# A change to a kernel

A Trainium2 kernel in raw Bass. Each change is traced through the code before it is run; then its result is given, and at the end why.

## The inputs

From the reference program:

~~~python
D_MODEL = 1024
BATCH = 1
SEQ = 256
DEPTH = 2
HEAD_DIM = 64
A_HEADS = 8
A_KV = 2
B_HEADS = 8
B_KV = 2
C_HEADS = 16
D_FF = 2816
GRID_W = 64
Q_BLOCK = 128
WINDOW = 128
NA_KH = 8
NA_KW = 16
ROPE_THETA = 10000.0
EPS = 1e-6
EVEN_IN = (A_HEADS + 2 * A_KV + B_HEADS + 2 * B_KV) * HEAD_DIM
EVEN_OUT = (A_HEADS + B_HEADS) * HEAD_DIM
ODD_IN = 3 * C_HEADS * HEAD_DIM
ODD_OUT = C_HEADS * HEAD_DIM
NEG_INF = -1e30
DEPTH_2 = 1
N_META = 16
BLK = 128
META_BLK = BLK
MLA_HEADS = 6
MLA_Q_RANK = 256
MLA_KV_RANK = 128
MLA_NOPE = 64
MLA_ROPE = 32
MLA_V = 64
DIFF_HEADS = 4
DIFF_QK = 32
DIFF_V = 2 * DIFF_QK
SWA_HEADS = 6
SWA_KV_HEADS = 2
SWA_HD = 64
REL_BUCKETS = 32
REL_MAX_DIST = 128
N_BIAS_HEADS = DIFF_HEADS + SWA_HEADS
D_FF_2 = -(-(8 * D_MODEL) // (3 * 256)) * 256
NEG_INF_2 = -1e30
D_IN = sum(IN_WIDTHS)
IN_OFFSETS = tuple(sum(IN_WIDTHS[:i + 1]) for i in range(len(IN_WIDTHS) - 1))
D_MIX = MLA_HEADS * MLA_V + DIFF_HEADS * DIFF_V + SWA_HEADS * SWA_HD
def setup_inputs(seed=0):
    out = dict(first_inputs(seed))
    for name, value in second_inputs(seed + 1).items():
        if name != "x":
            out[name + "_2"] = value
    return out
def setup_inputs(seed=0):
    import zlib
    import numpy as np
    out = dict(_drawn_inputs(seed))
    spreads = {}
    factors = {'a_q_norm': 5.744,
     'a_k_norm': 6.304,
     'b_sink': 8.0,
     'c_rel_bias': 2.761,
     'attn_norm_2': 3.943,
     'mla_q_norm_2': 8.0,
     'mla_kv_norm_2': 8.0,
     'diff_lambda_2': 64.0,
     'diff_subln_2': 39.177,
     'swa_sinks_2': 43.236,
     'ffn_norm_2': 4.041,
     'final_norm_2': 8.119}
    for name, (base, spread) in spreads.items():
        noise = np.random.default_rng([zlib.crc32(name.encode()), seed]).standard_normal(out[name].shape)
        drawn = base * np.exp(spread * noise) if base else spread * noise
        out[name] = __import__('jax').numpy.asarray(drawn.astype(out[name].dtype))
    for name, factor in factors.items():
        out[name] = (out[name] * factor).astype(out[name].dtype)
    return out
~~~

## The kernel

This version passes the check below. Parts that the changes do not touch are left out, as marked.

~~~python
import math
from contextlib import ExitStack
import numpy as np
import concourse.bass as bass
from concourse import mybir
F32 = mybir.dt.float32
F32R = mybir.dt.float32r
ACT = mybir.ActivationFunctionType
ALU = mybir.AluOpType
AX = mybir.AxisListType
P = 128
D = 1024
SEQ = 256
TT = SEQ // P
KT = D // P
FF = 2816
FT = FF // P
# ... lines 18 to 22 left out
GRID_W = 64
ROWS = SEQ // GRID_W
KH, KW = 8, 16
META = 16
KEYS2 = SEQ + META
KEY_AT = (0, P + META)
META_AT = P
SEEN = (P + META, KEYS2)
# ... lines 31 to 33 left out
N_BIAS = 10
REACH = KEYS2 - 1
NB_DIST = REACH + SEQ + 1
# ... lines 37 to 54 left out
M_DK, M_DV, M_SK, M_SV, M_CKV, M_KR, M_KRR, M_TMP1, M_TMP2, M_V, M_SQ, M_ROT = (
    0, 256, 512, 640, 768, 896, 928, 1056, 1088, 1120, 1504, 1632)
MWORK = 2144
MROWS = 64
# ... lines 59 to 108 left out
def constants():
    parts = constant_parts()
# ... lines 111 to 115 left out
    return (np.concatenate(list(parts.values()) + turned_tables() + latent_tables(), 1).astype(np.float32), onehot.astype(np.float32))
# ... lines 117 to 160 left out
N_PB = 4
ALL_UNITS = EVEN_U + ODD_U + SECOND_U
SECOND_PAIRS = [SECOND_U[i:i + 2] for i in range(0, len(SECOND_U), 2)]
# ... lines 164 to 196 left out
        out += [2 * 416 if kind == "second" and 6 <= i < 10 else BLK for i in range(n)]
    return out
def build(nc, a, out):
    ctx = ExitStack()
    with ctx:
        def sb(name, shape, dt=F32):
            return ctx.enter_context(nc.sbuf_tensor("sb_" + name, shape, dt))
        def sem(name):
            return ctx.enter_context(nc.semaphore(name))
# ... lines 206 to 213 stand in the diff
        work = sb("work", [P, TT, WORK])
        mwork = sb("mwork", [P, MWORK])
        qt = sb("qt", [P, 11, SEQ])
        kt = sb("kt", [P, 10, KEYS2])
        prob = sb("prob", [P, N_PB, TT, KEYS2])
        prob_t = sb("prob_t", [P, 2, 3 * SEQ])
        bias_t = sb("bias_t", [P, N_BT, TT, KEYS2])
        const = sb("const", [P, N_CONST])
        small = sb("small", [P, 640])
        ones = sb("ones", [P, P])[:, :]
        gain_rows = sb("gain_rows", [9 * KT, P])[:, :]
        gain_t = sb("gain_t", [P, 10 * KT])[:, :]
        row6 = sb("row6", [P, SEQ])[:, :]
# ... lines 227 to 230 left out
        axial = sb("axial", [P, 2, TT, HD])
        head_gain = sb("head_gain", [P, 2 * HD])
# ... lines 233 to 237 left out
        dist_dram = nc.dram_tensor("dist_dram", [N_BIAS, 2, NB_DIST], F32, kind="Internal").ap()
        near_dram = nc.dram_tensor("near_dram", [16, GRID_W, 2 * ROWS - 1, GRID_W], F32, kind="Internal").ap()
        far_dram = nc.dram_tensor("far_dram", [N_BIAS, SEQ, KEYS2], F32, kind="Internal").ap()
        gu = ctx.enter_context(nc.psum_tensor("gu", [P, 2, 2, 512], F32))
# ... lines 242 to 268 left out
        def out_pair(kind, pair):
# ... lines 270 to 274 left out
            return act_t[:, at, :]
# ... lines 276 to 327 left out
        proj_ready, head_sums, head_rstd, prep_done = sem("proj_ready"), sem("head_sums"), sem("head_rstd"), sem("prep_done")
        meta_ready, job_done, job_copied = sem("meta_ready"), sem("job_done"), sem("job_copied")
        meta_exchanged = sem("meta_exchanged")
# ... lines 331 to 361 left out
        MIX = {
# ... lines 363 to 384 left out
        def _(sp):
            def load(n, slot, src, width):
# ... lines 387 to 389 left out
                sp.dma_start(dst, src).then_inc(loaded[slot], 16)
            def ffn_loads(n0, gate, up, down):
# ... lines 392 to 397 left out
                def rows(n, slot, f):
                    src = down[bass.ds(f * P, P), :].rearrange("p (k c) -> p k c", k=1)
                    load(n, slot % RING, src, (1, D))
                columns(n0, n0, 0)
                first = 0
                if n0 == 0:
# ... lines 404 to 407 left out
                    first = 1
                with sp.Fori(first, FT // 2 - 2) as i:
# ... lines 410 to 480 left out
        def _(pool):
# ... lines 482 to 486 left out
            def sum_inner_squares():
                acc = sq_acc[:, 1, :]
                pool.wait_ge(inner_squares, 2)
                chain(nc.gpsimd.tensor_tensor(acc, inner_sq[:, 0, :], inner_sq[:, 1, :], ALU.add))
                pool.wait_ge(inner_squares, 3)
                chain(nc.gpsimd.tensor_tensor(acc, acc, inner_sq[:, 2, :], ALU.add))
                pool.wait_ge(inner_squares, 4)
                chain(nc.gpsimd.tensor_tensor(acc, acc, inner_sq[:, 3, :], ALU.add))
                nc.gpsimd.tensor_tensor(acc[:, 0:SEQ], acc[:, 0:SEQ], acc[:, SEQ:2 * SEQ], ALU.add).then_inc(inner_added, 1)
            def power(dst, src, rows=P):
                return nc.gpsimd.tensor_tensor(dst, src, minus_half[0:rows, :].broadcast_to([rows, src.shape[1]]), ALU.pow)
            def norm_rstd(j):
                i, c = INDEX[j], RSTD_COL[j]
                if j == 0:
                    pool.wait_ge(row_squares, TT)
                    chain(nc.gpsimd.tensor_scalar(mean_sq[:, c:c + TT], sq_sum[:, c:c + TT], 1.0 / D, EPS, ALU.mult, ALU.add))
# ... lines 503 to 507 left out
                if j == 7:
# ... lines 509 to 513 left out
                    chain(nc.gpsimd.tensor_scalar(m7, m7, 1.0, EPS, ALU.mult, ALU.add))
# ... lines 515 to 518 left out
            def rows_rstd(done, count, rows, c, sem_out):
                pool.wait_ge(done, count)
                chain(nc.gpsimd.tensor_scalar(mean_sq[0:rows, c:c + 1], sq_sum[0:rows, c:c + 1], 1.0 / D, EPS, ALU.mult, ALU.add))
                power(rstd[0:rows, c:c + 1], mean_sq[0:rows, c:c + 1], rows).then_inc(sem_out, 1)
            def head_norm(count, c0, c1, width, rows=P):
                pool.wait_ge(head_sums, count)
                chain(nc.gpsimd.tensor_scalar(hmean[0:rows, c0:c1], hsum[0:rows, c0:c1], 1.0 / width, EPS, ALU.mult, ALU.add))
                nc.gpsimd.tensor_tensor(hrstd[0:rows, c0:c1], hmean[0:rows, c0:c1],
                                        minus_half[0:rows, :].broadcast_to([rows, c1 - c0]), ALU.pow).then_inc(head_rstd, 1)
            def scale_latents():
# ... lines 529 to 538 left out
                v = mwork[0:MROWS, M_CKV:M_CKV + P]
                nc.gpsimd.tensor_scalar(v, v, hrstd[0:MROWS, 4:5], None, ALU.mult).then_inc(latent_scaled, 1)
            def rope_key(v, cos, sin, tmp1, tmp2, outs, rows):
# ... lines 542 to 545 left out
                return nc.gpsimd.tensor_tensor(outs.rearrange("p (r c) -> p r c", r=4), both(tmp1), both(tmp2), ALU.add)
# ... lines 547 to 565 left out
            def axial_keys():
                pool.wait_ge(tables_ready, 1)
                pool.wait_ge(prep_done, 1)
                pool.wait_ge(proj_ready, 2)
                pool.wait_ge(head_rstd, 1)
                parts = lambda z: z.rearrange("p (h a c) -> p h a c", h=2, a=2)
                for t in range(TT):
# ... lines 573 to 576 left out
                    for c1, c2 in ((0, 16), (16, 0)):
                        ins = nc.gpsimd.tensor_tensor(parts(t2)[:, :, :, c1:c1 + 16], parts(v)[:, :, :, c2:c2 + 16], sn[:, :, :, c1:c1 + 16], ALU.mult)
                    chain(ins)
                    chain(nc.gpsimd.tensor_tensor(t1, t1, t2, ALU.add))
# ... lines 581 to 585 left out
            def query_scales():
# ... lines 587 to 589 left out
                for pair in range(4):
# ... lines 591 to 595 left out
                    chain(nc.gpsimd.tensor_scalar(m, m, 1.0 / HD, EPS, ALU.mult, ALU.add))
                    chain(power(m, m))
                    nc.gpsimd.tensor_tensor(per_token(hrstd), per_token(hmean), both(r_scale), ALU.mult).then_inc(head_rstd, 1)
            def expand_biases():
# ... lines 600 to 602 left out
                for at, key, n in ((KEY_AT[0], 0, P), (KEY_AT[1], P, P), (META_AT, -META, META)):
                    table_at = 0 if at == META_AT else NB_DIST
                    src = bass.AP(dist_dram.tensor, table_at + REACH + key, [[2 * NB_DIST, N_BIAS], [-1, SEQ], [1, n]])
                    pool.dma_start(far_dram[:, :, at:at + n], src).then_inc(expanded, 16)
            def near_table():
                pool.wait_ge(x_updated, 4 * INDEX[2] + 4)
                n_rows = 2 * ROWS - 1
                for r in range(n_rows):
                    src = bass.AP(a["c_rel_bias"].tensor, (KH - ROWS + r) * 31 + KW - 1, [[15 * 31, 16], [-1, GRID_W], [1, GRID_W]])
                    pool.dma_start(near_dram[:, :, r, :], src).then_inc(near_gathered, 16)
                pool.wait_ge(near_gathered, 16 * n_rows)
                halves_of = [near_rows[GRID_W * i:GRID_W * (i + 1)].rearrange("p h r c -> p h (r c)") for i in range(2)]
                for g in range(2):
# ... lines 616 to 623 left out
                    for r in range(0, 4 * n_rows, 2):
                        nc.gpsimd.tensor_tensor(rows[:, r:r + 2], rows[:, r:r + 2], mask, ALU.add).then_inc(near_masked, 1)
# ... lines 626 to 632 left out
            def load_constants():
                pool.dma_start(const[:, P:], a["const"][:, P:N_CONST]).then_inc(consts_loaded, 16)
                for dst, src in [(k_gain, a["a_k_norm"][0]), (sub_gain, a["diff_subln_2"][0]),
                                 (sinks[:, 0:8], a["b_sink"][0]), (sinks[:, 8:14], a["swa_sinks_2"][0]),
                                 (lam_in, a["diff_lambda_2"][0].rearrange("a b -> (a b)"))]:
                    pool.dma_start(dst, src[None, :].broadcast_to([P, src.shape[0]])).then_inc(consts_loaded, 16)
                for dst, src in [(meta_x[0:META, :], a["meta_tokens_2"]), (onehot[:, 0:NB_DIST], a["onehot"][:, 0:NB_DIST]),
                                 (far_mask, a["onehot"][0:N_BIAS, NB_DIST:]), (onehot[:, NB_DIST:], a["rel_bias_2"])]:
                    pool.dma_start(dst, src).then_inc(consts_loaded, 16)
                g = a["mla_q_norm_2"][0].rearrange("(k z c) -> k z c", c=1, z=P)
                for dst, src in [(cq_gain_col[:, 0:1], g[0]), (cq_gain_col[:, 1:2], g[1]),
                                 (ckv_gain_col, a["mla_kv_norm_2"][0].rearrange("(z c) -> z c", c=1))]:
                    pool.dma_start(dst, src).then_inc(consts_loaded, 16)
# ... lines 646 to 664 left out
            def load_biases(b0, n):
                pool.wait_ge(expanded, 16 * 3)
                pool.wait_ge(near_stored, 64)
                for b in range(b0, b0 + n):
                    if b >= N_BT:
                        pool.wait_ge(max_ready, LAST_OF_BIAS[b - N_BT] + 1)
                    for i in range(2):
                        if b < 16:
                            dst = bias_t[GRID_W * i:GRID_W * (i + 1), b % N_BT, :, 0:SEQ]
                            src = bass.AP(near_dram.tensor, (b * GRID_W * (2 * ROWS - 1) + ROWS - 1 - i) * GRID_W,
                                          [[(2 * ROWS - 1) * GRID_W, GRID_W], [-2 * GRID_W, TT], [1, SEQ]])
                        else:
                            dst = bias_t[:, b % N_BT, i, 0:SEEN[i]]
                            head = b - 16 if b < 16 + DIFF_H else DIFF_H + SWA_ORDER[b - 16 - DIFF_H]
                            src = far_dram[head, i * P:(i + 1) * P, 0:SEEN[i]]
                        pool.dma_start(dst, src).then_inc(bias_loaded[b % N_BT], 16)
# ... lines 681 to 683 left out
            for step in PLAN:
# ... lines 685 to 709 left out
                if step[0] == "mix" and step[2] == "second":
# ... lines 711 to 713 left out
                    head_norm(8, 4, 5, 128, MROWS)
# ... lines 715 to 722 left out
            chain(nc.gpsimd.tensor_scalar(mean_sq[:, c + 1:c + 2], last_means[:, 0:1], last_means[:, 1:2], EPS, ALU.add, ALU.add))
            power(rstd[:, c + 1:c + 2], mean_sq[:, c + 1:c + 2]).then_inc(out_rstd, 1)
        @block.scalar
        def _(act):
            def split_hi(n, slot, loads, w=BLK, first=False):
                act.wait_ge(loaded[slot], 16 * loads)
                if not first:
# ... lines 730 to 734 left out
            def norm(j):
# ... lines 736 to 744 left out
                for b in range(4):
                    act.wait_ge(x_updated, 4 * i + b + 1)
                    for k in (2 * b, 2 * b + 1):
                        nc.scalar.activation(act_t[:, k, 0:SEQ], x[:, k, :], ACT.Copy, scale=gain_t[:, g + k:g + k + 1]).then_inc(h_hi, 1)
# ... lines 749 to 762 left out
            def meta_to_hi():
                act.wait_ge(meta_turned, 1)
                src = y[:, 2, 0:KT * META].rearrange("p (k c) -> p k c", k=KT)
                for d in range(2):
                    ins = nc.scalar.activation(meta_v[:, :, d, d, :], src, ACT.Copy)
# ... lines 768 to 818 left out
                        def split(c):
                            split_hi(base + c, (n0 + 3 * b + c) % RING, i + loads_of(n0 + 3 * b + c))
# ... lines 821 to 861 left out
            def copy_probs(un):
                act.wait_ge(probs_turned, un.t + 1)
                if un.u >= SECOND_U[0].u:
                    first = un if un.diff or un.t % 2 == 0 else ALL_UNITS[un.u - 1]
                    act.wait_ge(pv_done, first.t)
# ... lines 867 to 902 left out
            def latent_copy(step):
# ... lines 904 to 921 left out
                else:
                    ins = nc.scalar.activation(mwork[0:MROWS, M_V:M_V + MLA_H * HD], bank[0:MROWS, 0:MLA_H * HD], ACT.Copy)
                ins.then_inc(latent_copied, 1)
            def exchange(c0, w, src):
                nc.scalar.activation(mwork[32:MROWS, c0:c0 + w], src[0:32, :], ACT.Copy)
                return nc.scalar.activation(mwork[0:32, c0:c0 + w], src[32:MROWS, :], ACT.Copy)
            def second_mix(n0):
                t0 = RSTD_COL[7]
                over_rms = [rstd[:, t0 + t:t0 + t + 1] for t in range(TT)]
                used = MIX["second"][4]
                def split(m):
                    split_any(n0 + AHEAD + m)
# ... lines 934 to 936 left out
                exchange(M_DK, 512, y[:, 1, :]).then_inc(meta_exchanged, 1)
# ... lines 938 to 940 left out
                ins.then_inc(proj_ready, 1)
# ... lines 942 to 948 left out
                    nc.scalar.activation(kt[:, c, :], y[:, 2 + c, 0:KEYS2], ACT.Copy).then_inc(k_copied, 1)
                split(6)
                for un in SECOND_PAIRS[0]:
                    exp(un)
                split(7)
                for j, pair in enumerate(SECOND_PAIRS):
                    if j:
                        for un in SECOND_PAIRS[j - 1]:
                            if un.t is not None:
                                finish_unit(un)
                    if j == 1:
# ... lines 960 to 975 stand in the diff
                    if j < 4:
                        split(8 + 2 * j)
                    for step in {4: (0, 1, 2), 5: (7, 8), 6: (10, 11, 12)}.get(j, ()):
                        latent_copy(step)
                    if j == 4:
                        split(15)
                    if pair[0].diff:
                        copy_probs(pair[1])
                    else:
# ... lines 985 to 992 left out
                    if j == 1:
                        act.wait_ge(proj_ready, used + 2)
# ... lines 995 to 998 left out
                        act.wait_ge(meta_ready, 2)
                        nc.scalar.activation(mwork[0:MROWS, M_SQ:M_SQ + P], mwork[0:MROWS, M_CKV:M_CKV + P], ACT.Square,
                                             accum_out=hsum[0:MROWS, 4:5]).then_inc(head_sums, 1)
                    if j < 3:
                        split(9 + 2 * j)
                    for step in {4: (3, 5), 5: (9,)}.get(j, ()):
# ... lines 1005 to 1009 left out
            def even_mix(n0):
# ... lines 1011 to 1019 left out
                ins.then_inc(proj_ready, 1)
# ... lines 1021 to 1029 left out
                ins.then_inc(proj_ready, 1)
# ... lines 1031 to 1038 left out
                def split(c):
                    split_any(n0 + AHEAD + 4 + c)
# ... lines 1041 to 1047 left out
                act.wait_ge(proj_ready, 2)
# ... lines 1049 to 1073 left out
            def mix(kind, n0):
# ... lines 1075 to 1084 left out
                for j, (c0, w) in enumerate(groups):
# ... lines 1086 to 1094 left out
                    ins.then_inc(proj_ready, 1)
# ... lines 1096 to 1108 left out
            for at, src in ((6, a["final_norm"]), (7, a["ffn_norm_2"][0]), (8, a["attn_norm_2"][0])):
                act.dma_start(gain_rows[KT * at:KT * (at + 1), :], src.rearrange("(k p) -> k p", p=P)).then_inc(gains_loaded, 16)
# ... lines 1111 to 1127 left out
        def _(dve):
# ... lines 1129 to 1149 left out
            def to_x(version, b, scale):
# ... lines 1151 to 1153 left out
                else:
# ... lines 1155 to 1158 left out
                    src = mixed({2: "even", 5: "odd", 7: "second"}.get(version, "ffn"), b)
                    if version == 7 and b == 0:
                        dve.wait_ge(x_scaled, 2)
                    ins = nc.vector.scalar_tensor_tensor(out=x_bank(b), in0=src, scalar=scale, in1=x_bank(b), op0=ALU.mult, op1=ALU.add)
                ins.then_inc(x_updated, 1)
            def to_lo(j, b):
                i, g = INDEX[j], GAIN_COL[j]
                for k in (2 * b, 2 * b + 1):
                    dve.wait_ge(h_hi, 8 * i + k + 1)
                    nc.vector.scalar_tensor_tensor(out=act_t[:, k, SEQ:], in0=x[:, k, :], scalar=gain_t[:, g + k:g + k + 1],
                                                   in1=act_t[:, k, 0:SEQ].bitcast(F32), op0=ALU.mult, op1=ALU.subtract).then_inc(h_split, 1)
# ... lines 1170 to 1190 left out
            def add_squares(j):
                i, acc = INDEX[j], sq_acc[:, 0, :]
                dve.wait_ge(squares, 4 * i - 2)
                chain(nc.vector.tensor_tensor(acc, x_sq[:, 0, :], x_sq[:, 1, :], ALU.add))
                dve.wait_ge(squares, 4 * i - 1)
                chain(nc.vector.tensor_tensor(acc, acc, x_sq[:, 2, :], ALU.add))
                dve.wait_ge(squares, 4 * i)
                chain(nc.vector.tensor_tensor(acc, acc, x_sq[:, 3, :], ALU.add))
                nc.vector.tensor_tensor(acc[:, 0:SEQ], acc[:, 0:SEQ], acc[:, SEQ:2 * SEQ], ALU.add).then_inc(sums_added, 1)
            def mean_of(j):
                dve.wait_ge(sums_made, INDEX[j])
                c = RSTD_COL[j]
                if j == 7:
                    c6 = RSTD_COL[INNER]
                    nc.vector.tensor_scalar(mean_sq[:, c6:c6 + TT], y[:, 0, 0:TT], 1.0 / D, EPS, ALU.mult, ALU.add)
                    ins = nc.vector.tensor_scalar(mean_sq[:, c:c + TT], y[:, 0, TT:2 * TT], 1.0 / D, None, ALU.mult)
                else:
                    ins = nc.vector.tensor_scalar(mean_sq[:, c:c + TT], y[:, 0, 0:TT], 1.0 / D, EPS, ALU.mult, ALU.add)
# ... lines 1209 to 1221 left out
            def meta_to_lo():
                dve.wait_ge(meta_hi, 1)
                src = y[:, 2, 0:KT * META].rearrange("p (k c) -> p k c", k=KT)
                for d in range(2):
                    ins = nc.vector.tensor_tensor(meta_v[:, :, d, 1 - d, :], src, meta_v[:, :, d, d, :].bitcast(F32), ALU.subtract)
# ... lines 1227 to 1240 left out
            def add_half(tile, b, w):
                dve.wait_ge(half_copied, tile * 2 + (w + 1))
                nc.vector.tensor_tensor(sums[:, b, w, :], gu[:, b, w, 0:SEQ], halves[:, b, w, :], ALU.add).then_inc(gu_summed, 1)
# ... lines 1244 to 1246 left out
            def gate(tile, b):
                dve.wait_ge(tanh_done, tile + 1)
                nc.vector.scalar_tensor_tensor(out=gated[:, b, :], in0=tanhs[:, b, :], scalar=1.0, in1=sums[:, b, 0, :],
                                               op0=ALU.add, op1=ALU.mult).then_inc(gated_ready, 1)
# ... lines 1251 to 1303 left out
            def rope(v, cos, sin, half, outs, tmp1, tmp2):
# ... lines 1305 to 1312 left out
                for i in range(tiles):
                    for o in outs:
                        ins = nc.vector.tensor_tensor(o[:, i], tmp1[:, i], tmp2[:, i], ALU.add)
# ... lines 1316 to 1318 left out
            def head_sums_of(c0, n, s0):
                sums_v = hsum[:, s0:s0 + TT * n].rearrange("p (t h) -> p t h", t=TT)
                nc.vector.tensor_reduce(sums_v, heads_of(c0, n), AX.X, ALU.add).then_inc(head_sums, 1)
# ... lines 1322 to 1327 left out
            def even_groups(n0):
                def split(i):
                    split_any(n0 + AHEAD + i)
# ... lines 1331 to 1338 left out
                def turn_query(c):
# ... lines 1340 to 1348 left out
                    nc.vector.tensor_tensor(qt[:, (c + 4) % 8, :], work[:, 0, E_Q1:E_Q1 + SEQ], work[:, 0, E_Q2:E_Q2 + SEQ],
                                            ALU.add).then_inc(q_ready, 1)
# ... lines 1351 to 1353 left out
                dve.wait_ge(proj_ready, 1)
# ... lines 1355 to 1396 left out
            def turn_rot(i):
# ... lines 1398 to 1403 left out
                nc.vector.tensor_tensor(qt[0:rows, 8 + i, :], tmp[:, 0:SEQ], tmp[:, SEQ:], ALU.add).then_inc(rot_copied, 1)
            def copy_second_probs(j):
                first, un = SECOND_PAIRS[j]
                if un.diff:
                    return
                dve.wait_ge(probs_turned, un.t + 1)
                dve.wait_ge(pv_done, first.t)
                nc.vector.tensor_copy(prob_t[:, un.t % 2, 0:2 * SEQ], y[:, turn_bank(un), :]).then_inc(probs_t_ready, 1)
            def second_mix(n0):
                def split(m):
                    split_any(n0 + AHEAD + m)
                def add_metas(i):
                    dve.wait_ge(meta_exchanged, i + 1)
                    parts = [[(M_DK, 512, y[:, 1, :])], [(M_CKV, 96, gu[:, 0, 1, 416:512]), (M_CKV + 96, 64, gu[:, 1, 1, 416:480])],
                             [(M_SK, 256, gu[:, 0, 1, 0:256])]][i]
                    for c0, w, src in parts:
# ... lines 1420 to 1428 stand in the diff
                dve.wait_ge(rows_copied, 1)
                chunk_out(0, n0)
                split(4)
                split(5)
                chunk_out(1, n0)
                split(6)
                for un in SECOND_PAIRS[0]:
                    scores(un)
                for un in SECOND_PAIRS[0]:
# ... lines 1438 to 1483 left out
            def scores(un):
# ... lines 1485 to 1491 left out
                src = gu[:, un.u % 2, 0, :]
                if un.bias is None and not un.mask:
                    chain(nc.vector.tensor_reduce(neg_max[:, b, :], src.rearrange("p (t c) -> p t c", t=TT), AX.X, ALU.max, negate=True))
# ... lines 1495 to 1502 left out
                for t in range(TT):
                    w = width_of(un, t)
                    ins = nc.vector.tensor_tensor_reduce(out=prob[:, b, t, 0:w], in0=src[:, score_cols(un, t)], in1=added[:, t, 0:w], scale=1.0, scalar=-3e38,
                                                         op0=ALU.add, op1=ALU.max, accum_out=neg_max[:, b, t:t + 1])
# ... lines 1507 to 1512 left out
            def normalise(un):
                b = un.u % N_PB
                dve.wait_ge(exp_ready, un.u + 1)
                if un.sink is not None:
                    chain(nc.vector.tensor_tensor(p_sum[:, b, :], p_sum[:, b, :], e_sink[:, b, :], ALU.add))
# ... lines 1518 to 1521 left out
                if un.diff and un.diff[1]:
                    chain(nc.vector.tensor_scalar(p_rcp[:, b, :], p_rcp[:, b, :], lam, None, ALU.mult))
                    for t in range(TT):
                        w = width_of(un, t)
                        ins = nc.vector.scalar_tensor_tensor(out=prob[:, b, t, 0:w], in0=prob[:, b, t, 0:w], scalar=p_rcp[:, b, t:t + 1],
                                                             in1=prob[:, (b - 1) % N_PB, t, 0:w], op0=ALU.mult, op1=ALU.add)
# ... lines 1528 to 1568 left out
            def diff_sums():
# ... lines 1570 to 1574 left out
                nc.vector.tensor_reduce(hsum[:, 8:16].rearrange("p (t h) -> p t h", t=TT), tmp, AX.X, ALU.add).then_inc(head_sums, 1)
# ... lines 1576 to 1590 left out
            def sinks_lambda_distances():
# ... lines 1592 to 1595 left out
                nc.vector.tensor_reduce(lam_s, lam_prod.rearrange("p (a c) -> p a c", a=2), AX.X, ALU.add).then_inc(lam_sums, 1)
                dve.wait_ge(dist_done, 1)
                for c0, c1, bank in ((0, 512, 3), (512, NB_DIST, 1)):
                    nc.vector.tensor_copy(dist_bias[:, 0, c0:c1], y[0:N_BIAS, bank, 0:c1 - c0])
                    ins = nc.vector.tensor_tensor(dist_bias[:, 1, c0:c1], y[0:N_BIAS, bank, 0:c1 - c0], far_mask[:, c0:c1], ALU.add)
                ins.then_inc(dist_ready, 1)
            def finish_lambda():
                dve.wait_ge(lam_exp, 1)
                chain(nc.vector.tensor_tensor(lam, lam_e[:, 1:2], lam_e[:, 0:1], ALU.subtract))
                chain(nc.vector.tensor_scalar(lam, lam, -LAM_INIT, None, ALU.add))
# ... lines 1606 to 1655 left out
        def _(pe):
# ... lines 1657 to 1671 left out
            def column_sums(j):
                pe.wait_ge(sums_added, INDEX[j])
                if j == 7:
                    pe.wait_ge(inner_added, 1)
                for s in range(2 if j == 7 else 1):
                    for t in range(TT):
                        ins = nc.tensor.matmul(y[:, 0, s * TT + t:s * TT + t + 1], sq_acc[:, s, t * P:(t + 1) * P],
                                               ones[:, 0:1], start=True, stop=True)
                ins.then_inc(sums_made, 1)
            def first_tile(n, j):
                i = INDEX[j]
                for k in range(KT):
                    pe.wait_ge(h_split, 8 * i + k + 1)
                    for w in range(2):
# ... lines 1686 to 1689 left out
                        parts = [(w_hi, 2 * SEQ), (w_lo, SEQ)]
                        if k == KT - 1:
                            parts.reverse()
                        for q, (part, width) in enumerate(parts):
                            ins = nc.tensor.matmul(gu[:, 0, w, 0:width], part[:, s, cols], act_t[:, k, 0:width],
# ... lines 1695 to 1697 left out
            def opening_tile():
                for k, w in [(0, 0), (1, 0), (0, 1), (1, 1)] + [(k, w) for k in range(2, KT) for w in range(2)]:
                    pe.wait_ge(h_split, k + 1)
                    pe.wait_ge(hi_done, w + 1)
                    nc.tensor.matmul(gu[:, 0, w, :], w_hi[:, w, k * P:(k + 1) * P], act_t[:, k, :], start=(k == 0), stop=False)
                for w in range(2):
                    pe.wait_ge(lo_done, w + 1)
                    for k in range(KT):
                        ins = nc.tensor.matmul(gu[:, 0, w, 0:SEQ], w_lo[:, w, k * P:(k + 1) * P], act_t[:, k, 0:SEQ], start=False, stop=(k == KT - 1))
                    ins.then_inc(block_used, 1)
            def gate_up(n, slot, tile, b, between=None):
                for w in range(2):
# ... lines 1710 to 1713 left out
                    for k in range(KT):
# ... lines 1715 to 1717 left out
                        parts = [(w_hi, 2 * SEQ), (w_lo, SEQ)]
                        if k == KT - 1:
                            parts.reverse()
                        for i, (part, width) in enumerate(parts):
                            ins = nc.tensor.matmul(gu[:, b, w, 0:width], part[:, s, cols], act_t[:, k, 0:width],
                                                   start=(k == 0 and i == 0), stop=(k == KT - 1 and i == 1))
                    ins.then_inc(block_used, 1)
            def cols_block(n, slot, rhs_hi, rhs_lo, first):
                s = slot % RING
                pe.wait_ge(lo_done, n + 1)
                for b in range(4):
                    for c in range(2):
                        cols = slice((2 * b + c) * P, (2 * b + c + 1) * P)
                        for i, (part, rhs) in enumerate(((w_hi, rhs_hi), (w_hi, rhs_lo), (w_lo, rhs_hi))):
                            ins = nc.tensor.matmul(y[:, b, c * SEQ:(c + 1) * SEQ], part[:, s, cols], rhs,
                                                   start=(first and c == 0 and i == 0), stop=False, skip_group_check=True)
# ... lines 1734 to 1754 left out
            def last_cols(n, parts, order, done, kind="ffn"):
                waited = []
                for f, b in order:
                    rhs_hi, rhs_lo = parts[f]
                    s = (n + f) % RING
                    if f not in waited:
                        done(f)
                        pe.wait_ge(lo_done, n + f + 1)
                        waited.append(f)
                    last = f == len(parts) - 1
# ... lines 1765 to 1773 left out
            def last_rows(n, parts, done):
                for t in range(TT):
                    tok = slice(t * P, (t + 1) * P)
                    for f, (lhs_hi, lhs_lo) in enumerate(parts):
                        s = (n + f) % RING
                        if t == 0:
                            done(f)
                            pe.wait_ge(lo_done, n + f + 1)
                        last = f == len(parts) - 1
# ... lines 1783 to 1788 left out
                for f, (lhs_hi, lhs_lo) in enumerate(parts):
                    s = (n + f) % RING
                    for i, (lhs, part) in enumerate(((lhs_hi, w_hi), (lhs_hi, w_lo), (lhs_lo, w_hi))):
                        ins = nc.tensor.matmul(y[:, 3, :], lhs[:, P:2 * P], part[:, s, 512:1024],
                                               start=False, stop=(f == len(parts) - 1 and i == 2), skip_group_check=True)
# ... lines 1794 to 1810 left out
            def ffn(n0, tile0, j):
                rows = j == 8
                def down(n, slot, tile, b, first=False):
# ... lines 1814 to 1816 left out
                    else:
                        cols_block(n, slot, hid_t[:, b, 0, :], hid_t[:, b, 1, :], first)
# ... lines 1819 to 1832 left out
                if j > 0:
                    column_sums(j)
# ... lines 1835 to 1838 left out
                down(n0 + 4, n0 + 4, tile0, 0, first=True)
# ... lines 1840 to 1852 left out
                parts = [(hid_t[:, h, 0, :], hid_t[:, h, 1, :]) for h in (1, 0, 2)]
                done = lambda f: pe.wait_ge(hidden_split, tile0 + FT - 3 + f + 1)
                if rows:
                    last_rows(n - 3, parts, done)
                else:
                    last_cols(n - 3, parts, [(f, b) for b in range(3) for f in range(2)] + [(2, b) for b in range(3)] + [(f, 3) for f in range(3)], done)
            def project(kind, n0, j):
                _, groups, _, _, g0 = MIX[kind]
                for g, (c0, w) in enumerate(groups):
                    if g >= 2:
                        pe.wait_ge(proj_ready, g0 + g - 1)
                    for q in range(4):
# ... lines 1865 to 1867 left out
                        for kk in range(2):
# ... lines 1869 to 1871 left out
                            for t in range(TT):
                                hi = act_t[:, k, t * P:(t + 1) * P]
                                lo = act_t[:, k, SEQ + t * P:SEQ + (t + 1) * P]
# ... lines 1875 to 1878 left out
                        if (g, q) == (0, 2):
                            column_sums(j)
# ... lines 1881 to 1887 left out
            def second_rows(n0, first, blocks, w, tokens, metas, free=()):
# ... lines 1889 to 1891 left out
                for q in range(blocks):
                    n = n0 + first + q
                    s = n % RING
                    pe.wait_ge(lo_done, n + 1)
                    for kk in range(per):
                        k = per * q + kk
                        if first == 0:
                            pe.wait_ge(h_split, 8 * INDEX[7] + k + 1)
                        for t in range(TT):
                            hi = act_t[:, k, t * P:(t + 1) * P]
                            lo = act_t[:, k, SEQ + t * P:SEQ + (t + 1) * P]
                            dst, fresh = tokens[t]
# ... lines 1904 to 1911 stand in the diff
                        for dst, fresh, c0 in metas:
                            for i, part in enumerate((w_hi, w_lo)):
                                ins = nc.tensor.matmul(dst, both, part[:, s, kk * w + c0:kk * w + c0 + dst.shape[1]],
                                                       start=(fresh and k == 0 and i == 0), stop=(k == KT - 1 and i == 1), skip_group_check=True)
                    ins.then_inc(block_used, 1)
                    yield q
            def second_chunk(c, n0):
                n = n0 + CHUNK_BLOCK[c]
                s = n % RING
                pe.wait_ge(lo_done, n + 1)
                if c == 1:
                    pe.wait_ge(proj_ready, MIX["second"][4] + 1)
                if c == 2:
                    pe.wait_ge(proj_ready, MIX["second"][4] + 3)
                if c == 3:
                    pe.wait_ge(meta_ready, 3)
                if c == 4:
                    pe.wait_ge(k_copied, 3)
                for k in range(KT):
                    cols = slice(k * P, (k + 1) * P)
                    hi, lo = act_t[:, k, 0:SEQ], act_t[:, k, SEQ:]
                    for i, (part, rhs) in enumerate(((w_hi, hi), (w_hi, lo), (w_lo, hi))):
                        ins = nc.tensor.matmul(gu[:, CHUNK_BANK[c], 1, 0:SEQ], part[:, s, cols], rhs,
                                               start=(k == 0 and i == 0), stop=(k == KT - 1 and i == 2))
                ins.then_inc(block_used, 1)
            def second_keys(dst, c0, m0):
                for t in range(TT):
                    nc.tensor.transpose(dst[:, KEY_AT[t]:KEY_AT[t] + P], wcol(t, c0), ident)
# ... lines 1940 to 1968 left out
            def second_turn(j):
# ... lines 1970 to 1975 left out
                for t in range(TT):
                    if units[0].diff:
                        src = prob[:, units[0].u % N_PB, t, META_AT:META_AT + META]
                        dst = y[0:META, 1 - turn_bank(units[0]), t * P:(t + 1) * P]
                    else:
                        both = meta_prob[:, META_PROB[units[0].u], :, :, :].rearrange("p h t c -> p (h t c)")
                        src = both[:, t * META:(t + 3) * META]
                        dst = y[0:3 * META, turn_bank(units[t]), 3 * P:4 * P]
                    ins = nc.tensor.transpose(dst, src, ident)
# ... lines 1985 to 2012 left out
            def latent(step):
# ... lines 2014 to 2032 left out
                elif step == 1:
                    ins = second_keys(bank, S_CKV, M_CKV)
# ... lines 2035 to 2053 left out
            def odd_chunk(c, n0):
# ... lines 2055 to 2057 left out
                if c < 2:
                    pe.wait_ge(proj_ready, MIX["odd"][4] + c + 1)
                else:
                    pe.wait_ge(qk_ready, c - 1)
                for k in range(KT):
                    cols = slice(k * P, (k + 1) * P)
                    hi, lo = act_t[:, k, 0:SEQ], act_t[:, k, SEQ:]
# ... lines 2065 to 2127 left out
            def even_rows(n0, g):
                for q in range(2):
# ... lines 2130 to 2132 left out
                    for kk in range(4):
# ... lines 2134 to 2136 left out
                        for t in range(TT):
                            hi = act_t[:, k, t * P:(t + 1) * P]
                            lo = act_t[:, k, SEQ + t * P:SEQ + (t + 1) * P]
# ... lines 2140 to 2144 left out
                        if (g, q, kk) == (0, 1, 1):
                            column_sums(1)
# ... lines 2147 to 2158 left out
            def even_query(c, n0, between=None):
# ... lines 2160 to 2164 left out
                for k in range(KT):
# ... lines 2166 to 2168 left out
                    hi, lo = act_t[:, k, 0:SEQ], act_t[:, k, SEQ:]
# ... lines 2170 to 2195 left out
            def even_mix(n0):
                pair = lambda j: EVEN_U[2 * j:2 * j + 2]
                def scores_of(j):
                    pe.wait_ge(proj_ready, 2)
# ... lines 2200 to 2267 left out
            def second_mix(n0):
                used = MIX["second"][4]
                pe.wait_ge(meta_split, 1)
                for q in second_rows(n0, 0, 4, 512, [(gu[:, 0, t, :], True) for t in range(TT)], [(y[0:MROWS, 1, :], True, 0)]):
# ... lines 2272 to 2277 left out
                        ins = nc.tensor.matmul(y[:, 0, at + t * P:at + (t + 1) * P], rstd[:, c + t:c + t + 1].broadcast_to([P, P]), ident,
                                               start=True, stop=True)
                ins.then_inc(rows_made, 1)
                pe.wait_ge(proj_ready, used + 1)
                pe.wait_ge(meta_ready, 1)
                for c in range(2):
                    second_keys(y[:, 2 + c, :], S_DK + P * c, M_DK + P * c).then_inc(k_turned, 1)
                second_chunk(1, n0)
                second_scores(0)
                latents = second_rows(n0, 6, 4, 416, [(gu[:, t, 1, 0:416], True) for t in range(TT)],
                                      [(gu[0:MROWS, 0, 1, 416:512], False, 256), (gu[0:MROWS, 1, 1, 416:480], False, 352)], [(chunk_ready, 2)])
                keys = second_rows(n0, 10, 2, 256, [(gu[:, 1, 1, t * SEQ:(t + 1) * SEQ], t == 0) for t in range(TT)],
                                   [(gu[0:MROWS, 0, 1, 0:256], True, 0)], [(proj_ready, used + 2), (meta_ready, 2)])
                next(latents)
                for j in range(len(SECOND_PAIRS)):
                    if j:
                        second_values(j - 1)
                    if j < 2:
                        next(latents)
                    if j == 2:
                        next(keys)
                    if j == 3:
                        pe.wait_ge(proj_ready, used + 3)
                        pe.wait_ge(meta_ready, 3)
# ... lines 2302 to 2314 stand in the diff
                        next(latents)
                    if j == 1:
                        next(keys)
                    if j == 2:
                        second_chunk(2, n0)
                    if j == 3:
                        second_chunk(4, n0)
                    for step in {4: (3, 4, 5), 5: (9,)}.get(j, ()):
                        latent(step)
# ... lines 2324 to 2385 left out
~~~

## The check

Each version is built for the chip and then run in the instruction-level simulator with its race detector on. The run must end, and the outputs must be finite and agree with the reference within bounds. A version can fail by a data race, a semaphore race, a deadlock, NaN or inf, wrong values, a read of memory that it has not written, or a refusal by the build. The simulator fills memory that was never written with NaN and refuses most reads of bytes that still belong to an earlier tile.

## Change 1, to the kernel above

~~~diff
--- before.py
+++ after.py
@@ -206,8 +206,8 @@
         w_raw = sb("w_raw", [P, RING, BLK])
         w_hi = sb("w_hi", [P, RING, BLK], F32R)
         w_lo = sb("w_lo", [P, RING, BLK], F32R)
+        act_t = sb("act_t", [P, KT, 2 * SEQ], F32R)
         meta_t = sb("meta_t", [P, KT * 4 * META + META], F32R)
-        act_t = sb("act_t", [P, KT, 2 * SEQ], F32R)
         hid_t = sb("hid_t", [P, 3, 2, SEQ], F32R)
         out_t = sb("out_t", [P, 2, 2 * SEQ], F32R)
         x = sb("x", [P, KT, SEQ])
@@ -960,16 +960,15 @@
                         act.wait_ge(block_used, n0 + 10)
                         exchange(M_CKV, 96, gu[:, 0, 1, 416:512])
                         exchange(M_CKV + 96, 64, gu[:, 1, 1, 416:480]).then_inc(meta_exchanged, 1)
-                        act.wait_ge(meta_ready, 2)
                         for t in range(TT):
                             ins = nc.scalar.activation(wcol(t, S_CQ, 416), gu[:, t, 1, 0:416], ACT.Copy, scale=over_rms[t])
                         ins.then_inc(proj_ready, 1)
                     if j == 2:
                         act.wait_ge(block_used, n0 + 12)
-                        exchange(M_SK, 256, gu[:, 0, 1, 0:256]).then_inc(meta_exchanged, 1)
                         for t in range(TT):
                             ins = nc.scalar.activation(wcol(t, S_SK, 256), gu[:, 1, 1, t * SEQ:(t + 1) * SEQ], ACT.Copy, scale=over_rms[t])
                         ins.then_inc(proj_ready, 1)
+                        exchange(M_SK, 256, gu[:, 0, 1, 0:256]).then_inc(meta_exchanged, 1)
                     if j == 3:
                         act.wait_ge(k_turned, 3)
                         nc.scalar.activation(kt[:, 2, :], gu[:, 1, 1, 0:KEYS2], ACT.Copy).then_inc(k_copied, 1)
@@ -1420,9 +1419,9 @@
                         z = mwork[0:MROWS, c0:c0 + w]
                         ins = nc.vector.tensor_tensor(z, src[0:MROWS, :], z, ALU.add)
                     ins.then_inc(meta_ready, 1)
-                for m in range(2):
-                    split(m)
+                split(0)
                 mean_of(7)
+                split(1)
                 split(2)
                 add_metas(0)
                 split(3)
@@ -1904,8 +1903,8 @@
                             for i, (lhs, part) in enumerate(((hi, w_hi), (hi, w_lo), (lo, w_hi))):
                                 ins = nc.tensor.matmul(dst, lhs, part[:, s, kk * w:(kk + 1) * w],
                                                        start=(fresh and k == 0 and i == 0), stop=(k == KT - 1 and i == 2), skip_group_check=True)
-                    if first == 0 and q == 3:
-                        column_sums(7)
+                        if first == 0 and k == KT - 2:
+                            column_sums(7)
                     for kk in range(per):
                         k = per * q + kk
                         both = meta_t[:, k * 4 * META:k * 4 * META + MROWS]
@@ -2302,13 +2301,13 @@
                         pe.wait_ge(chunk_ready, 3)
                         second_keys(gu[:, 1, 1, :], S_SK, M_SK).then_inc(k_turned, 1)
                         second_chunk(3, n0)
-                    for step in {4: (0, 1, 2), 5: (6, 7), 6: (10, 11)}.get(j, ()):
+                    for step in {4: (0, 1), 5: (6, 7), 6: (10, 11)}.get(j, ()):
                         latent(step)
                     if j == 7:
                         half_block(n0 + IN2_BLOCKS, "second", 2, (0, 1))
                     if j + 1 < len(SECOND_PAIRS):
                         second_scores(j + 1)
-                    for step in {5: (8,), 6: (12,)}.get(j, ()):
+                    for step in {4: (2,), 5: (8,), 6: (12,)}.get(j, ()):
                         latent(step)
                     second_turn(j)
                     if j == 0:
~~~

### Trace

1. The hunks, in order.
 - H1: `act_t` and `meta_t` swap places in SBUF allocation order; shapes are unchanged.
 - H2a: ScalarE, j == 1, loses `act.wait_ge(meta_ready, 2)` between the two `exchange` calls and the copies of `gu[:, t, 1, 0:416]` into `work`. PSUM banks `gu[:, 0, 1]` and `gu[:, 1, 1]`.
 - H2b: ScalarE, j == 2, `exchange(M_SK, 256, gu[:, 0, 1, 0:256])` moves behind the `S_SK` copies and their `proj_ready` increment.
 - H3: VectorE, `mean_of(7)` moves ahead of `split(1)`; semaphore `sums_made`, bank `y[:, 0]`.
 - H4: TensorE, `column_sums(7)` moves into the `kk` loop, at `k == KT - 2`.
 - H5: TensorE, `latent(2)` at j == 4 moves behind `second_scores(5)`.

2. H1. Both tensors are F32R with the same sizes as before, so the total does not change. `act_t` rows are 8 × 512 × 4 = 16384 bytes, so `meta_t` starts 16384 bytes later and keeps 4-byte alignment. The read `meta_t[:, k * 4 * META:k * 4 * META + MROWS]` ends at column 7 × 64 + 64 = 512 for k = 7, inside the 528 columns. The definition of `meta_v` is left out. This hunk closes on the printed lines.

3. H2a, the layout. `gu` is `[P, 2, 2, 512]` in F32, so each `gu[:, t, w, :]` is 512 × 4 = 2048 bytes, one bank. The `latents` projection writes tokens into `gu[:, t, 1, 0:416]` and metas into `gu[0:MROWS, 0, 1, 416:512]` and `gu[0:MROWS, 1, 1, 416:480]`. Tokens and metas therefore share two banks, at disjoint columns, and both cover partitions 0 to 63, quadrants 0 and 1.

4. H2a, the readers. ScalarE waits `block_used >= n0 + 10`, runs four exchange copies, and the last does `.then_inc(meta_exchanged, 1)`. The first increment came from `exchange(M_DK, 512, y[:, 1, :])`, so this one brings the count to 2. VectorE's `add_metas(1)` waits `dve.wait_ge(meta_exchanged, i + 1)`, that is 2, and then runs `tensor_tensor(z, src[0:MROWS, :], z, ALU.add)` with `src` = `gu[:, 0, 1, 416:512]` and then `gu[:, 1, 1, 416:480]`. It ends with `ins.then_inc(meta_ready, 1)`, which gives `meta_ready` = 2. The call of `add_metas(1)` is in lines left out; the entry `parts[1]` and TensorE's `(meta_ready, 2)` fix what it does.

5. H2a, the question: does anything still keep ScalarE's token copies apart from VectorE's adds? Before the change ScalarE stood at `act.wait_ge(meta_ready, 2)` until both adds were complete. After it, the instruction behind the last exchange is `activation(wcol(0, S_CQ, 416), gu[:, 0, 1, 0:416], ...)`, then the same for t = 1, over all 128 partitions. No wait lies between the increment of `meta_exchanged` and these reads. The increment releases VectorE to read bank `gu[:, 0, 1]`, partitions 0 to 63, at the moment ScalarE starts its 416-column read of that bank. In the other direction, `add_metas(1)` waits only for `meta_exchanged`; no printed line makes it wait for `proj_ready >= used + 2`. The passing code had ScalarE raise that count only after `meta_ready` reached 2, so a VectorE wait on it ahead of `add_metas(1)` would have deadlocked there and cannot exist.

6. H2a, whether two reads matter. The Trainium skill, "PSUM — Partial Sum Buffer", states that two different engines on one bank and quadrant at the same time collide, that this includes a ScalarE read against a VectorE read, and that disjoint columns do not help. Columns 0:416 against 416:512 in quadrants 0 and 1 are that case. The remaining `act.wait_ge(meta_ready, 2)` stands later, ahead of the `Square` of `mwork[0:MROWS, M_CKV:M_CKV + P]`, behind the token copies in ScalarE's stream, and so covers only the SBUF read. The pairs ScalarE t = 0 with VectorE part 0, and ScalarE t = 1 with VectorE part 1, are unordered on every schedule.

7. H2a, TensorE's reuse. `keys` overwrites both banks only after `free` = `[(proj_ready, used + 2), (meta_ready, 2)]`, which names both readers separately. The lines that apply `free` are left out. The later write remains covered, so the fault is the bank conflict alone.

8. H2b. Token keys are in `gu[:, 1, 1]`, meta keys in `gu[0:MROWS, 0, 1, 0:256]`. `proj_ready` = used + 3 no longer follows the exchange. Who relies on it? Besides `lo_done`, `second_chunk(2)` waits `proj_ready >= used + 3` only and writes `gu[:, CHUNK_BANK[2], 1, 0:SEQ]`. If that bank index were 0, the passing code would already collide with `add_metas(2)`, which reads `gu[:, 0, 1, 0:256]` and is covered only by `meta_ready` = 3; that wait belongs to `c == 3`. So chunk 2 goes to `gu[:, 1, 1]`, whose reader is the token copy that raises `proj_ready`. Chunk 3 waits `meta_ready >= 3`, which follows `meta_exchanged` = 3 and thereby the moved exchange. `add_metas(2)` starts after that exchange completes. No cycle arises, since the exchange needs only `block_used >= n0 + 12`.

9. H3 with H4. For `first == 0`, 4 blocks carry KT = 8, so `per` = 2 and k = 6 is q = 3, kk = 0. `column_sums(7)` is still issued once, in block 3, after `pe.wait_ge(lo_done, n + 1)` with n = n0 + 3. For `latents` and `keys`, `first` is 6 and 10, so nothing is added. `ins` inside `column_sums` is local and leaves the `block_used` increment alone. Its matmuls use `start=True` on `y[:, 0]`, while the open groups are in `gu[:, 0, t]` and `y[0:MROWS, 1]`, other banks.

10. H3, the deadlock question. `mean_of(7)` waits `sums_made >= INDEX[7]`, which needs `lo_done >= n0 + 4`, blocks n0 to n0 + 3. `split(m)` handles block `n0 + AHEAD + m`. Ahead of `mean_of(7)` VectorE has now split through `n0 + AHEAD`, before the change through `n0 + AHEAD + 1`. The new order needs AHEAD >= 3; the passing order proves only AHEAD >= 2. The value of `AHEAD` is left out, so this stays open. `sums_added` and `inner_added` are waited for as before.

11. H5. TensorE's order of latent steps is still 0, 1, 2, then `second_turn(4)`, then 3. ScalarE at j == 4 runs `latent_copy` 0, 1, 2 before its probability work. `latent_copy(2)` now depends on `second_scores(5)` being issued; its waits and the position of `exp` for the pair are left out. Steps 8 and 12 sit at the same place for j = 5 and 6, which shows the slot is usable there but does not prove it for step 2.

12. Weighing. The printed lines show one fault certain on every schedule: after H2a, ScalarE's reads of `gu[:, t, 1, 0:416]` and VectorE's reads in `add_metas(1)` share bank and quadrants with no semaphore between them. A deadlock from H3 would be met earlier, but it is only possible, with AHEAD = 2, and one from H5 would come later, at j == 4. The remaining doubt is whether the detector reports a conflict of two reads at disjoint columns; the check lists PSUM bank conflicts among data races. The forecast is a bank conflict at j == 1 of the second mix.

Verdict before the run: it fails with a data race (chance of passing: 22 in 100).

### Result

The version failed with a data race.

~~~text
PsumBankConflict: PSUM bank conflict (core 0): DVE READ(gu) and the earlier Activation READ(gu) both use PSUM bank 1, partitions 0-31, and nothing orders them: the earlier instruction is Activation instruction #959 and engine DVE is only synchronized with Activation instructions through #958.
Prior Instruction I-2250 : ACT Activation out=[dt.float32@sb_work_set+768:[[7744, 128], [1, 416]]] in=[dt.float32@gu_set+512:[[2048, 128], [1, 416]], 0, dt.float32@sb_small_set+60:[[640, 128], [1, 1]], 0] func=ActivationFunctionType.Copy 
Current Instruction I-4266 : DVE TensorTensor wait:S[meta_exchanged]>=2 out=[dt.float32@sb_mwork_set+768:[[2144, 64], [1, 96]]] in=[dt.float32@gu_set+928:[[2048, 64], [1, 96]], dt.float32@sb_mwork_set+768:[[2144, 64], [1, 96]]] op=AluOpType.add 
  Fil
~~~

## Trying a fix

Steps 5 and 6 found this fault. Activation #959, the copy of `gu[:, 0, 1, 0:416]` scaled by `rstd`, and DVE I-4266, the first add of `add_metas(1)` released by `meta_exchanged>=2`, read PSUM bank 1, partitions 0-31, unordered. ScalarE needs its `meta_ready` wait back ahead of both copies.

~~~diff
--- before.py
+++ after.py
@@ -961,4 +961,5 @@
                         exchange(M_CKV, 96, gu[:, 0, 1, 416:512])
                         exchange(M_CKV + 96, 64, gu[:, 1, 1, 416:480]).then_inc(meta_exchanged, 1)
+                        act.wait_ge(meta_ready, 2)
                         for t in range(TT):
                             ins = nc.scalar.activation(wcol(t, S_CQ, 416), gu[:, t, 1, 0:416], ACT.Copy, scale=over_rms[t])
~~~

With the wait back, both adds finish before ScalarE reads either token bank again, in the order that passed before. The moved `mean_of(7)` evidently did not block, since the run reached `add_metas(1)`. At j == 2 the token copies use `gu[:, 1, 1]` and the exchange `gu[:, 0, 1]`, and `add_metas(2)` still follows the exchange. The remaining risk is a second fault hidden so far: the later `latent(2)` against the left-out waits of `latent_copy(2)`, or `second_chunk(2)` released before the moved exchange. Chance of passing: 72 in 100.

The patched version passed the check.

The run confirms that the unordered pair is gone and that the rest of the change passes with it; the patched version was not run on a chip. The patch cures the fault by undoing H2a alone. `meta_ready` rises only after both adds, so with this semaphore the wait has to stand ahead of the t = 0 copy. That copy therefore also waits for the add on `gu[:, 1, 1, 416:480]`, which its own bank does not require. H1, H2b, H3, H4 and H5 passed together; none was tested alone.

## Why change 1 failed

The Trainium skill, "PSUM — Partial Sum Buffer", gives the rule that decides the case: two engines on one bank and quadrant at once collide, reads and disjoint columns included. By that page a chip is harmed too when the reads overlap: status 1004 and wrong read data (not run). Before the change, `act.wait_ge(meta_ready, 2)` held both token copies until `add_metas(1)` had finished.

The trace in hindsight. Steps 5 and 6 decided it, and the message names the t = 0 pair that they predicted. The first result settles step 12's doubt: the detector reports two reads at disjoint columns. Step 12 is wrong that the check lists PSUM bank conflicts among data races: the printed check names only a data race, and it is the result that shows a bank conflict counted as one. It also shows that `mean_of(7)` returned, so step 10's deadlock did not occur. The t = 1 pair is not reported, but the restored wait in the patched version covers it. Step 4 inferred the left-out call of `add_metas(1)`, step 7 the left-out use of `free`, step 8 the value of `CHUNK_BANK[2]`. Step 11 rested on left-out waits; the patched version ended with H5 in place, so the deadlock feared there did not occur either.

To carry over. When a wait is removed between accesses of two different engines to PSUM, reduce both operands to bank and quadrant. If they share both, look for a semaphore that still orders them, even if both only read and their columns are disjoint.
